# Attention pipeline: gain-scaling of transposed queries and keys gathered on one engine, and the softmax normalisation moved to a later trip

A Trainium2 kernel in raw Bass, reviewed for correctness before it was run.

## The reference

~~~python
import jax, jax.numpy as jnp
from jax import lax
import numpy as np
D_MODEL = 1024
BATCH = 1
SEQ = 256
DEPTH = 2
CHUNK = 64
N_EVEN = (DEPTH + 1) // 2
N_ODD = DEPTH // 2
EPS = 1e-6
NEG_INF = -1e30
HEAD_DIM = 64
A_HEADS = 8
A_KV_HEADS = 2
A_GROUP = A_HEADS // A_KV_HEADS
A_WINDOW = 128
A_WIN_CHUNKS = A_WINDOW // CHUNK
B_HEADS = 8
B_LEFT_CHUNKS = 8
B_MAX_REL = 256
A_Q_W = A_HEADS * HEAD_DIM
A_KV_W = A_KV_HEADS * HEAD_DIM
B_W = B_HEADS * HEAD_DIM
IN_W = A_Q_W + 2 * A_KV_W + 3 * B_W
IN_SPLITS = [A_Q_W, A_Q_W + A_KV_W, A_Q_W + 2 * A_KV_W, A_Q_W + 2 * A_KV_W + B_W, A_Q_W + 2 * A_KV_W + 2 * B_W]
MIX_W = A_Q_W + B_W
C_HEADS = 16
C_Q_LORA = 384
C_KV_LORA = 256
C_NOPE = 64
C_ROPE = 32
C_QK = C_NOPE + C_ROPE
C_V = 64
ROPE_THETA = 10000.0
Q_BLOCK = 128
D_FF = 2816
N_EXPERTS = 8
TOP_K = 2
EXPERT_FF = 3584
kernel_name = "hybrid_chunk_causal_swa_u2_mla_moe"
def rms_norm(x, g):
    xf = x.astype(jnp.float32)
    y = xf * lax.rsqrt(jnp.mean(xf * xf, axis=-1, keepdims=True) + EPS)
    return (y * g.astype(jnp.float32)).astype(x.dtype)
def swiglu(h, w_gate, w_up, w_down):
    return (jax.nn.silu(h @ w_gate) * (h @ w_up)) @ w_down
def alibi_slopes(n):
    return jnp.asarray(2.0 ** (-8.0 * np.arange(1, n + 1) / n), dtype=jnp.float32)
def band_indices(n_chunks, back):
    band = (back + 1) * CHUNK
    idx = jnp.arange(n_chunks)[:, None] * CHUNK - back * CHUNK + jnp.arange(band)[None, :]
    return jnp.maximum(idx, 0), idx >= 0
def mixer_a(q, k, v, q_gain, k_gain, sinks):
    b, s = q.shape[:2]
    nc = s // CHUNK
    band = A_WIN_CHUNKS * CHUNK
    q = rms_norm(q, q_gain)
    k = rms_norm(k, k_gain)
    idx, valid = band_indices(nc, A_WIN_CHUNKS - 1)
    kb = jnp.take(k, idx, axis=1)
    vb = jnp.take(v, idx, axis=1)
    qc = q.reshape(b, nc, CHUNK, A_KV_HEADS, A_GROUP, HEAD_DIM)
    sc = jnp.einsum("bcikgd,bcjkd->bckgij", qc, kb).astype(jnp.float32) * (HEAD_DIM ** -0.5)
    dist = jnp.abs(jnp.arange(CHUNK)[:, None] - jnp.arange(band)[None, :] + (band - CHUNK)).astype(jnp.float32)
    slopes = alibi_slopes(A_HEADS).reshape(A_KV_HEADS, A_GROUP)
    sc = sc - slopes[:, :, None, None] * dist
    sc = jnp.where(valid[None, :, None, None, None, :], sc, NEG_INF)
    sink = sinks.astype(jnp.float32).reshape(A_KV_HEADS, A_GROUP)[:, :, None, None]
    m = jnp.maximum(jnp.max(sc, axis=-1, keepdims=True), sink)
    p = jnp.exp(sc - m)
    p = (p / (jnp.sum(p, axis=-1, keepdims=True) + jnp.exp(sink - m))).astype(v.dtype)
    o = jnp.einsum("bckgij,bcjkd->bcikgd", p, vb)
    return o.reshape(b, s, A_HEADS * HEAD_DIM)
def mixer_b(q, k, v, q_gain, k_gain, rel_bias):
    b, s = q.shape[:2]
    nc = s // CHUNK
    band = (B_LEFT_CHUNKS + 1) * CHUNK
    q = rms_norm(q, q_gain)
    k = rms_norm(k, k_gain)
    idx, valid = band_indices(nc, B_LEFT_CHUNKS)
    kb = jnp.take(k, idx, axis=1)
    vb = jnp.take(v, idx, axis=1)
    qc = q.reshape(b, nc, CHUNK, B_HEADS, HEAD_DIM)
    sc = jnp.einsum("bcihd,bcjhd->bchij", qc, kb).astype(jnp.float32) * (HEAD_DIM ** -0.5)
    rel = jnp.arange(CHUNK)[:, None] - jnp.arange(band)[None, :] + (band - CHUNK)
    rel = jnp.clip(rel, -B_MAX_REL, B_MAX_REL) + B_MAX_REL
    sc = sc + rel_bias.astype(jnp.float32)[:, rel]
    sc = jnp.where(valid[None, :, None, None, :], sc, NEG_INF)
    p = jax.nn.softmax(sc, axis=-1).astype(v.dtype)
    o = jnp.einsum("bchij,bcjhd->bcihd", p, vb)
    return o.reshape(b, s, B_HEADS * HEAD_DIM)
def rope_tables(s):
    pos = jnp.arange(s, dtype=jnp.float32)
    inv_freq = 1.0 / (ROPE_THETA ** (jnp.arange(0, C_ROPE, 2, dtype=jnp.float32) / C_ROPE))
    ang = pos[:, None] * inv_freq[None, :]
    ang = jnp.concatenate([ang, ang], axis=-1)
    return jnp.cos(ang), jnp.sin(ang)
def apply_rope(x, cos, sin):
    half = x.shape[-1] // 2
    rot = jnp.concatenate([-x[..., half:], x[..., :half]], axis=-1)
    return (x.astype(jnp.float32) * cos[None, :, None, :] + rot.astype(jnp.float32) * sin[None, :, None, :]).astype(x.dtype)
def mixer_c(h, w_dq, q_a_gain, w_uq, w_dkv, kv_a_gain, w_ukv, q_gain, k_gain, w_o):
    b, s, _ = h.shape
    cq = rms_norm(h @ w_dq, q_a_gain)
    q = (cq @ w_uq).reshape(b, s, C_HEADS, C_QK)
    ckv_kr = h @ w_dkv
    ckv = rms_norm(ckv_kr[..., :C_KV_LORA], kv_a_gain)
    k_rope = ckv_kr[..., C_KV_LORA:]
    kv = (ckv @ w_ukv).reshape(b, s, C_HEADS, C_NOPE + C_V)
    k_nope, v = kv[..., :C_NOPE], kv[..., C_NOPE:]
    k = jnp.concatenate([k_nope, jnp.broadcast_to(k_rope[:, :, None, :], (b, s, C_HEADS, C_ROPE))], axis=-1)
    q = rms_norm(q, q_gain)
    k = rms_norm(k, k_gain)
    cos, sin = rope_tables(s)
    q = jnp.concatenate([q[..., :C_NOPE], apply_rope(q[..., C_NOPE:], cos, sin)], axis=-1)
    k = jnp.concatenate([k[..., :C_NOPE], apply_rope(k[..., C_NOPE:], cos, sin)], axis=-1)
    nb = s // Q_BLOCK
    q_blocks = q.reshape(b, nb, Q_BLOCK, C_HEADS, C_QK).transpose(1, 0, 2, 3, 4)
    key_chunk = jnp.arange(s) // CHUNK
    scale = C_QK ** -0.5
    def block(args):
        qb, blk = args
        sc = jnp.einsum("bqhd,bkhd->bhqk", qb, k).astype(jnp.float32) * scale
        q_chunk = (blk * Q_BLOCK + jnp.arange(Q_BLOCK)) // CHUNK
        mask = key_chunk[None, :] <= q_chunk[:, None]
        sc = jnp.where(mask[None, None], sc, NEG_INF)
        p = jax.nn.softmax(sc, axis=-1).astype(v.dtype)
        return jnp.einsum("bhqk,bkhd->bqhd", p, v)
    o = lax.map(block, (q_blocks, jnp.arange(nb)))
    o = o.transpose(1, 0, 2, 3, 4).reshape(b, s, C_HEADS * C_V)
    return o @ w_o
def moe_swiglu(h, router, e_gate, e_up, e_down):
    b, s, d = h.shape
    xt = h.reshape(b * s, d)
    logits = (xt @ router).astype(jnp.float32)
    top_vals, top_idx = lax.top_k(logits, TOP_K)
    w = jax.nn.softmax(top_vals, axis=-1)
    gates = jnp.einsum("nk,nke->ne", w, jax.nn.one_hot(top_idx, N_EXPERTS, dtype=jnp.float32)).astype(h.dtype)
    out = jnp.zeros_like(xt)
    for e in range(N_EXPERTS):
        out = out + gates[:, e:e + 1] * swiglu(xt, e_gate[e], e_up[e], e_down[e])
    return out.reshape(b, s, d)
def setup_inputs(seed: int = 0) -> dict:
    key = jax.random.key(seed)
    ks = iter(jax.random.split(key, 32))
    def w(shape, fan_in):
        return jax.random.normal(next(ks), shape, jnp.float32) * (fan_in ** -0.5)
    def gain(shape):
        return 1.0 + 0.02 * jax.random.normal(next(ks), shape, jnp.float32)
    return {
        "x": jax.random.normal(next(ks), (BATCH, SEQ, D_MODEL), jnp.float32),
        "ev_attn_norm": gain((N_EVEN, D_MODEL)),
        "ev_w_in": w((N_EVEN, D_MODEL, IN_W), D_MODEL),
        "ev_a_q_norm": gain((N_EVEN, HEAD_DIM)),
        "ev_a_k_norm": gain((N_EVEN, HEAD_DIM)),
        "ev_a_sinks": 0.5 * jax.random.normal(next(ks), (N_EVEN, A_HEADS), jnp.float32),
        "ev_b_q_norm": gain((N_EVEN, HEAD_DIM)),
        "ev_b_k_norm": gain((N_EVEN, HEAD_DIM)),
        "ev_b_rel_bias": 0.1 * jax.random.normal(next(ks), (N_EVEN, B_HEADS, 2 * B_MAX_REL + 1), jnp.float32),
        "ev_w_out": w((N_EVEN, MIX_W, D_MODEL), MIX_W),
        "ev_ffn_norm": gain((N_EVEN, D_MODEL)),
        "ev_w_gate": w((N_EVEN, D_MODEL, D_FF), D_MODEL),
        "ev_w_up": w((N_EVEN, D_MODEL, D_FF), D_MODEL),
        "ev_w_down": w((N_EVEN, D_FF, D_MODEL), D_FF),
        "od_attn_norm": gain((N_ODD, D_MODEL)),
        "od_w_dq": w((N_ODD, D_MODEL, C_Q_LORA), D_MODEL),
        "od_q_a_norm": gain((N_ODD, C_Q_LORA)),
        "od_w_uq": w((N_ODD, C_Q_LORA, C_HEADS * C_QK), C_Q_LORA),
        "od_w_dkv": w((N_ODD, D_MODEL, C_KV_LORA + C_ROPE), D_MODEL),
        "od_kv_a_norm": gain((N_ODD, C_KV_LORA)),
        "od_w_ukv": w((N_ODD, C_KV_LORA, C_HEADS * (C_NOPE + C_V)), C_KV_LORA),
        "od_q_norm": gain((N_ODD, C_QK)),
        "od_k_norm": gain((N_ODD, C_QK)),
        "od_w_o": w((N_ODD, C_HEADS * C_V, D_MODEL), C_HEADS * C_V),
        "od_ffn_norm": gain((N_ODD, D_MODEL)),
        "od_router": w((N_ODD, D_MODEL, N_EXPERTS), D_MODEL),
        "od_e_gate": w((N_ODD, N_EXPERTS, D_MODEL, EXPERT_FF), D_MODEL),
        "od_e_up": w((N_ODD, N_EXPERTS, D_MODEL, EXPERT_FF), D_MODEL),
        "od_e_down": w((N_ODD, N_EXPERTS, EXPERT_FF, D_MODEL), EXPERT_FF),
    }
def reference(x, ev_attn_norm, ev_w_in, ev_a_q_norm, ev_a_k_norm, ev_a_sinks, ev_b_q_norm, ev_b_k_norm,
              ev_b_rel_bias, ev_w_out, ev_ffn_norm, ev_w_gate, ev_w_up, ev_w_down,
              od_attn_norm, od_w_dq, od_q_a_norm, od_w_uq, od_w_dkv, od_kv_a_norm, od_w_ukv,
              od_q_norm, od_k_norm, od_w_o, od_ffn_norm, od_router, od_e_gate, od_e_up, od_e_down):
    b, s, _ = x.shape
    for layer in range(DEPTH):
        i = layer // 2
        if layer % 2 == 0:
            h = rms_norm(x, ev_attn_norm[i])
            proj = h @ ev_w_in[i]
            a_q, a_k, a_v, b_q, b_k, b_v = jnp.split(proj, IN_SPLITS, axis=-1)
            out_a = mixer_a(a_q.reshape(b, s, A_HEADS, HEAD_DIM),
                            a_k.reshape(b, s, A_KV_HEADS, HEAD_DIM),
                            a_v.reshape(b, s, A_KV_HEADS, HEAD_DIM),
                            ev_a_q_norm[i], ev_a_k_norm[i], ev_a_sinks[i])
            out_b = mixer_b(b_q.reshape(b, s, B_HEADS, HEAD_DIM),
                            b_k.reshape(b, s, B_HEADS, HEAD_DIM),
                            b_v.reshape(b, s, B_HEADS, HEAD_DIM),
                            ev_b_q_norm[i], ev_b_k_norm[i], ev_b_rel_bias[i])
            x = x + jnp.concatenate([out_a, out_b], axis=-1) @ ev_w_out[i]
            h = rms_norm(x, ev_ffn_norm[i])
            x = x + swiglu(h, ev_w_gate[i], ev_w_up[i], ev_w_down[i])
        else:
            h = rms_norm(x, od_attn_norm[i])
            x = x + mixer_c(h, od_w_dq[i], od_q_a_norm[i], od_w_uq[i], od_w_dkv[i], od_kv_a_norm[i],
                            od_w_ukv[i], od_q_norm[i], od_k_norm[i], od_w_o[i])
            h = rms_norm(x, od_ffn_norm[i])
            x = x + moe_swiglu(h, od_router[i], od_e_gate[i], od_e_up[i], od_e_down[i])
    return x
_drawn_inputs = setup_inputs
def setup_inputs(seed=0):
    import zlib
    import numpy as np
    out = dict(_drawn_inputs(seed))
    spreads = {}
    factors = {'ev_attn_norm': 4.529,
     'ev_a_k_norm': 3.171,
     'ev_a_sinks': 5.145,
     'ev_b_q_norm': 7.709,
     'ev_b_k_norm': 3.019,
     'od_q_a_norm': 4.307,
     'od_kv_a_norm': 8.0,
     'od_q_norm': 4.085,
     'od_k_norm': 4.319,
     'od_ffn_norm': 8.0}
    for name, (base, spread) in spreads.items():
        noise = np.random.default_rng([zlib.crc32(name.encode()), seed]).standard_normal(out[name].shape)
        drawn = base * np.exp(spread * noise) if base else spread * noise
        out[name] = __import__('jax').numpy.asarray(drawn.astype(out[name].dtype))
    for name, factor in factors.items():
        out[name] = (out[name] * factor).astype(out[name].dtype)
    return out
~~~

## The kernel before

This version passed the check below.

Parts that the change does not touch are left out, as marked.

~~~python
from contextlib import ExitStack
import numpy as np
import concourse.bass as bass
from concourse import mybir
ALU = mybir.AluOpType
ACT = mybir.ActivationFunctionType
AX = mybir.AxisListType
F32 = mybir.dt.float32
F32R = mybir.dt.float32r
I32 = mybir.dt.int32
P = 128
D = 1024
KD = D // P
SEQ = 256
TB = SEQ // P
CHUNK = 64
EPS = 1e-6
NEG = -1e30
HD = 64
A_HEADS, A_KV, B_HEADS = 8, 2, 8
IN_W = 2304
MAX_REL = 256
C_HEADS, C_NOPE, C_ROPE, C_V = 16, 64, 32, 64
C_QK = C_NOPE + C_ROPE
Q_LORA, KV_LORA = 384, 256
D_FF = 2816
N_EXP = 8
E_FF = 3584
CAP = 128
OVER = 3
SLOTS = N_EXP + OVER
NW = 512
RING = 7
PIECE = KD * NW
SPLITS = 4
QUARTER = PIECE // 4
LEAD = SPLITS
HEADS0 = A_HEADS + B_HEADS
HEADS = HEADS0 + C_HEADS
KBUFS = 4
LANES = 128 + 256
A_Q, A_K, A_V, B_Q, B_K, B_V = 0, 512, 640, 768, 1280, 1792
C_ID, C_TRI, C_IOTA, C_DIST, C_MASK, C_ROT = 0, 128, 256, 384, 768, 1152
C_ALL = C_ROT + TB * 2 * C_ROPE
# ... lines 45 to 63 left out
def plan(w, last):
    pieces, quarters = [], []
    def add(stage, src, nk, n, place, kind="", c=0):
        per = 2 if n <= NW else 1
        first = len(quarters)
# ... lines 69 to 106 left out
def trunk(nc, a, out, last=4):
# ... lines 108 to 112 left out
    NQ = len(quarters)
    order = expert_order()
    EQ = 4 * len(order)
    NCH = E_FF // NW
# ... lines 117 to 121 left out
    with ExitStack() as ctx:
        def sb(name, shape, dt=F32):
            return ctx.enter_context(nc.sbuf_tensor(name, shape, dt))
        def sem(name):
            return ctx.enter_context(nc.semaphore(name))
# ... lines 127 to 130 left out
        h = sb("h", [P, TB, D])
        hT_hi = sb("hT_hi", [P, KD, SEQ], F32R)
        hT_lo = sb("hT_lo", [P, KD, SEQ], F32R)
        aT_hi = sb("aT_hi", [P, 5, SEQ], F32R)
        aT_lo = sb("aT_lo", [P, 5, SEQ], F32R)
        gs = sb("gs", [P, TB, NW])
        act_t = sb("act_t", [P, TB, NW])
# ... lines 138 to 140 left out
        g_rows = sb("g_rows", [35, P])
        g_cols = sb("g_cols", [P, 35])
        gq = sb("gq", [P, C_QK])
        gk = sb("gk", [P, C_QK])
        sinks = sb("sinks", [P, A_HEADS])
        eps = sb("eps", [P, 1])
        ss = sb("ss", [P, 66])
# ... lines 148 to 156 left out
        G_QA, G_KVA, G_AQ, G_AK, G_BQ, G_BK, G_CQ, G_CK = 24, 27, 29, 30, 31, 32, 33, 34
# ... lines 158 to 164 left out
        acf = act_t[:, :, :].rearrange("p t n -> p (t n)")
        qkT = hf[:, 0:1024].rearrange("p (b n) -> p b n", b=2)
        sc = hf[:, 1024:1024 + 2 * LANES].rearrange("p (b n) -> p b n", b=2)
        pn = gsf[:, 0:2 * LANES].rearrange("p (b n) -> p b n", b=2)
# ... lines 169 to 174 left out
        bank = [ctx.enter_context(nc.psum_tensor(f"bank{i}", [P, NW], F32)) for i in range(8)]
# ... lines 176 to 179 left out
        x_loaded = sem("x_loaded")
        consts_loaded = sem("consts_loaded")
        rows_cleared = sem("rows_cleared")
        rows_loaded = sem("rows_loaded")
        gains_loaded = sem("gains_loaded")
        ones_set = sem("ones_set")
        gains_turned = sem("gains_turned")
        gain_cols_ready = sem("gain_cols_ready")
        act_step = sem("act_step")
        dve_step = sem("dve_step")
        norm_sqrt = sem("norm_sqrt")
        rinv_ready = sem("rinv_ready")
        h_ready_dve = sem("h_ready_dve")
        h_ready_act = sem("h_ready_act")
        hT_turned = sem("hT_turned")
        hT_hi_ready = sem("hT_hi_ready")
        hT_lo_ready = sem("hT_lo_ready")
        copied_act = sem("copied_act")
        copied_dve = sem("copied_dve")
        x_added = sem("x_added")
        squared = sem("squared")
        head_ss = sem("head_ss")
        head_sqrt = sem("head_sqrt")
        head_rinv = sem("head_rinv")
        normed_dve = sem("normed_dve")
        normed_pool = sem("normed_pool")
        braw_loaded = sem("braw_loaded")
        bias_ready = sem("bias_ready")
        k_ready = sem("k_ready")
        qk_turned = sem("qk_turned")
        qT_ready = sem("qT_ready")
        kT_ready = sem("kT_ready")
        scored = sem("scored")
        max_ready = sem("max_ready")
        exp_ready = sem("exp_ready")
        p_ready = sem("p_ready")
        p_turned = sem("p_turned")
        pT_ready = sem("pT_ready")
        pv_done = sem("pv_done")
        o_hi = sem("o_hi")
        o_lo = sem("o_lo")
        silu_ready = sem("silu_ready")
        hidden_ready = sem("hidden_ready")
        hidden_turned = sem("hidden_turned")
        aT_hi_ready = sem("aT_hi_ready")
        aT_lo_ready = sem("aT_lo_ready")
        lat_ss = sem("lat_ss")
        lat_rinv = sem("lat_rinv")
        lat_ready = sem("lat_ready")
        lat_turned = sem("lat_turned")
        lat_hi = sem("lat_hi")
        lat_lo = sem("lat_lo")
        stored = sem("stored")
        lin = []
        na = nd = 0
        for s in ("in", "out", "dq", "dkv", "uq", "ukv", "o"):
            for j, n in enumerate(stage_pieces(s)):
                add = s in ("out", "o")
                na, nd = na + (not add), nd + (not add)
                lin.append(dict(stage=s, piece=n, j=j, n=pieces[n]["n"], add=add, na=na, nd=nd))
        dest = {"in": lambda t, j, n: proj[:, t, j * NW:j * NW + n], "dq": lambda t, j, n: lat[:, t, :],
                "dkv": lambda t, j, n: lkv[:, t, :], "uq": lambda t, j, n: qc[:, t, j * NW:j * NW + n],
                "ukv": lambda t, j, n: kv[:, t, j * NW:j * NW + n]}
        stage_lin = lambda s: [(i, c) for i, c in enumerate(lin) if c["stage"] == s]
        def sources(g):
            if g < A_HEADS:
                kvh = g // (A_HEADS // A_KV)
                return (lambda t: proj[:, t, A_Q + g * HD:A_Q + (g + 1) * HD],
                        lambda t: proj[:, t, A_K + kvh * HD:A_K + (kvh + 1) * HD],
                        lambda t: proj[:, t, A_V + kvh * HD:A_V + (kvh + 1) * HD], HD)
            if g < HEADS0:
                b = g - A_HEADS
                return (lambda t: proj[:, t, B_Q + b * HD:B_Q + (b + 1) * HD],
                        lambda t: proj[:, t, B_K + b * HD:B_K + (b + 1) * HD],
                        lambda t: proj[:, t, B_V + b * HD:B_V + (b + 1) * HD], HD)
            c = g - HEADS0
            return (lambda t: qc[:, t, c * C_QK:(c + 1) * C_QK],
                    lambda t: kbuf[:, g % KBUFS, t, :],
                    lambda t: kv[:, t, c * 128 + C_NOPE:(c + 1) * 128], C_QK)
        def o_place(dst, g):
            m = g % HEADS0
            r = 64 * (m % 2)
            return dst[r:r + 64, m // 2, :]
        def o_psum(g):
            r = 64 * (g % 2)
            return bank[6 + g % 2][r:r + 64, 0:SEQ]
        if last >= 4:
            route = sb("route", [P, 16, TB * N_EXP])
# ... lines 268 to 301 left out
        X_ADDS = {0: 0, 1: 4, 2: 8, 3: 12}
        block = ctx.enter_context(nc.Block())
        @block.sync
        def _(sp):
# ... lines 306 to 320 left out
            for n, p in enumerate(pieces):
# ... lines 322 to 324 left out
                if p["stage"] == "ffn" and p["place"] >= 5 and all(pieces[m]["stage"] != "ffn" for m in before):
                    sp.wait_ge(pv_done, HEADS0)
                dst = ring[:, p["place"], 0:p["nk"] * p["n"]].rearrange("p (k n) -> p k n", k=p["nk"])
                sp.dma_start(dst, p["src"]).then_inc(arrived[p["place"]], 16)
            if last >= 4:
                def load(e, i, kind, c):
# ... lines 331 to 336 left out
                    dst = ring[:, i % RING, :].rearrange("p (k n) -> p k n", k=src.shape[1])
                    sp.dma_start(dst, src).then_inc(arrived[i % RING], 16)
                for i, (kind, c) in enumerate(order):
                    if i < RING:
# ... lines 341 to 463 left out
        def _(pe):
            def three(dst, hi, lo, whi, wlo, first, final):
                pe.matmul(dst, hi, whi, start=first, stop=False)
                pe.matmul(dst, lo, whi, start=False, stop=False)
                return pe.matmul(dst, hi, wlo, start=False, stop=final)
            def product(q, dst, s_hi, s_lo):
                n, k0, kn = quarters[q]
                p = pieces[n]
                pe.wait_ge(lo_ready, q + 1)
                for k in range(k0, k0 + kn):
                    for t in range(TB):
                        for o in range(0, p["n"], NW):
                            m = min(NW, p["n"] - o)
                            at = (k - k0) * p["n"] + o
                            mm = three(dst(t, o // NW)[:, 0:m], s_hi(k, t), s_lo(k, t),
                                       w_hi[:, q % SPLITS, at:at + m], w_lo[:, q % SPLITS, at:at + m],
                                       *flags(p, k))
                mm.then_inc(quarter_used, 1)
# ... lines 482 to 489 left out
            def turn_norm(n):
                pe.wait_ge(h_ready_dve, n + 1)
                pe.wait_ge(h_ready_act, n + 1)
                for b in range(4):
                    for kk in range(2):
                        for t in range(TB):
                            k = 2 * b + kk
                            at = kk * SEQ + t * P
                            mm = pe.transpose(bank[b][:, at:at + P], h[:, t, k * P:(k + 1) * P], ident)
                    mm.then_inc(hT_turned, 1)
            def projection(stage, s_hi, s_lo):
                for i, c in stage_lin(stage):
                    if i >= 2:
                        prev = lin[i - 2]
                        pe.wait_ge(copied_act, prev["na"])
                        pe.wait_ge(copied_dve, prev["nd"])
                    p = pieces[c["piece"]]
                    for q in range(p["q0"], p["q1"]):
                        product(q, lambda t, half: bank[4 + 2 * (i % 2) + t], s_hi, s_lo)
            def attention(g0, g1):
                for i in range(g0, g1 + 4):
                    if i < g1:
                        qs, ks, _, w = sources(i)
                        if i >= HEADS0:
                            pe.wait_ge(k_ready, i - HEADS0 + 1)
                        for j, src in enumerate((qs(0), qs(1), ks(0), ks(1))):
                            mm = pe.transpose(bank[i % 2][0:w, j * P:(j + 1) * P], src, ident)
                        mm.then_inc(qk_turned, 1)
                    j = i - 1
                    if g0 <= j < g1:
                        w = sources(j)[3]
                        pe.wait_ge(kT_ready, j + 1)
                        if j >= 2:
                            pe.wait_ge(max_ready, j - 1)
                        s = bank[2 + j % 2]
                        buf = qkT[0:w, j % 2, :]
                        pe.matmul(s[:, 0:P], buf[:, 0:P], buf[:, SEQ:SEQ + P], start=True, stop=True)
                        pe.matmul(s[:, P:LANES], buf[:, P:SEQ], buf[:, SEQ:2 * SEQ], start=True, stop=True)\
                          .then_inc(scored, 1)
                    j = i - 3
                    if g0 <= j < g1:
                        pe.wait_ge(p_ready, j + 1)
                        for m in range(3):
                            mm = pe.transpose(bank[4 + j % 2][:, m * P:(m + 1) * P],
                                              pn[:, j % 2, m * P:(m + 1) * P], ident)
                        mm.then_inc(p_turned, 1)
                    j = i - 4
                    if g0 <= j < g1:
                        vs = sources(j)[2]
                        pe.wait_ge(pT_ready, j + 1)
                        if j >= 2:
                            pe.wait_ge(o_lo, j - 1)
                        o = o_psum(j)
                        pe.matmul(o, vs(0), pT[:, j % 2, 0:SEQ], start=True, stop=False)
                        pe.matmul(o[:, P:SEQ], vs(1), pT[:, j % 2, SEQ:LANES], start=False, stop=True)\
                          .then_inc(pv_done, 1)
            def ffn():
                chunks = max(pieces[n]["c"] for n in stage_pieces("ffn")) + 1
                width = [min(NW, D_FF - c * NW) for c in range(chunks)]
                def turn(c):
                    pe.wait_ge(hidden_ready, c + 1)
                    for b in range(width[c] // P):
                        for t in range(TB):
                            at = (b % 2) * SEQ + t * P
                            mm = pe.transpose(bank[2 * (c % 2) + b // 2][:, at:at + P],
                                              act_t[:, t, b * P:(b + 1) * P], ident)
                    mm.then_inc(hidden_turned, 1)
                for n in stage_pieces("ffn"):
# ... lines 558 to 568 left out
                    for q in range(p["q0"], p["q1"]):
                        if p["kind"] == "down":
                            product(q, lambda t, half: bank[4 + 2 * t + half], sT(aT_hi), sT(aT_lo))
                        else:
                            product(q, lambda t, half: bank[base + t], sT(hT_hi), sT(hT_lo))
                    if p["kind"] == "up" and c == 0 or p["kind"] == "down" and c < chunks - 2:
                        turn(c if p["kind"] == "up" else c + 1)
            pe.wait_ge(consts_loaded, 16)
            pe.wait_ge(gains_loaded, 16 * 11)
# ... lines 578 to 582 left out
            pe.wait_ge(normed_pool, 1)
            attention(0, HEADS0)
            pe.wait_ge(o_lo, HEADS0)
            projection("out", sT(hT_hi), sT(hT_lo))
            if last >= 2:
# ... lines 588 to 590 left out
            if last >= 3:
# ... lines 592 to 596 left out
                for k in range(5):
                    for t in range(TB):
                        src = lat[:, t, k * P:(k + 1) * P] if k < 3 else lkv[:, t, (k - 3) * P:(k - 2) * P]
                        mm = pe.transpose(bank[k // 2][:, (k % 2) * SEQ + t * P:(k % 2) * SEQ + (t + 1) * P],
                                          src, ident)
                mm.then_inc(lat_turned, 1)
                pe.wait_ge(lat_lo, 5)
# ... lines 604 to 612 left out
        def experts_act(act, norm):
# ... lines 614 to 635 left out
            with act.Fori(0, slots) as s:
                def split(q):
# ... lines 638 to 642 left out
                    act.activation(w_hi[:, (NQ + q) % SPLITS, :], ring[:, i % RING, j * QUARTER:(j + 1) * QUARTER],
                                   ACT.Copy).then_inc(hi_ready, 1)
                def turned(c):
                    act.wait_ge(e_turned, s * NCH + (c + 1))
                    act.activation(aT_hi[:, 0:4, c % 2 * CAP:(c % 2 + 1) * CAP], bank[6 + c % 2][:, :].rearrange("p (a n) -> p a n", a=4),
                                   ACT.Copy).then_inc(e_aT_hi, 1)
                for i, (kind, c) in enumerate(order):
                    for j in range(4):
# ... lines 651 to 661 left out
                act.wait_ge(quarter_used, s * EQ + (NQ + EQ))
                act.activation(y[:, 0:NW], bank[4][:, :], ACT.Copy).then_inc(y_act, 1)
        @block.scalar
        def _(act):
            for dst, keys in ((bias0, P), (bias1, 2 * P)):
                src = bass.AP(a["ev_b_rel_bias"].tensor, MAX_REL + 1 - P,
                              [[1, P], [2 * MAX_REL + 1, B_HEADS], [1, keys]])
                act.dma_start(dst, src).then_inc(braw_loaded, 16)
            act.dma_start(sinks[:, :], a["ev_a_sinks"].to_broadcast([P, A_HEADS])).then_inc(rows_loaded, 16)
            act.dma_start(gq[:, :], a["od_q_norm"].to_broadcast([P, C_QK])).then_inc(rows_loaded, 16)
            act.dma_start(gk[:, :], a["od_k_norm"].to_broadcast([P, C_QK])).then_inc(rows_loaded, 16)
# ... lines 673 to 678 left out
            def split_to(q1):
                while split[0] < min(q1, NQ):
# ... lines 681 to 687 left out
                    m = kn * p["n"]
                    at = k0 * p["n"]
                    act.activation(w_hi[:, q % SPLITS, 0:m], ring[:, p["place"], at:at + m], ACT.Copy)\
                       .then_inc(hi_ready, 1)
                    split[0] += 1
            def norm(n):
                if n == 0:
                    act.wait_ge(x_loaded, 16)
                    act.wait_ge(ones_set, 1)
                else:
                    act.wait_ge(x_added, X_ADDS[n])
                for t in range(TB):
                    last_ = act.activation(h[:, t, :], xres[:, t, :], ACT.Square, accum_out=ss[:, t:t + 1])
                link(last_)
                act.activation(rt[:, 0:TB], ss[:, 0:TB], ACT.Sqrt, bias=eps[:, 0:1], scale=1.0 / D)\
                   .then_inc(norm_sqrt, 1)
                if n < 3:
                    act.wait_ge(rinv_ready, n + 1)
                    act.activation(h[:, 1, :], xres[:, 1, :], ACT.Copy, scale=rinv[:, 1:2])\
                       .then_inc(h_ready_act, 1)
                    if n == 0:
                        act.wait_ge(gain_cols_ready, 1)
                for k in range(KD):
                    if k % 2 == 0:
                        act.wait_ge(hT_turned, 4 * n + k // 2 + 1)
                    src = bank[k // 2][:, (k % 2) * SEQ:(k % 2 + 1) * SEQ]
                    gain = 1.0 if n == 3 else g_cols[:, g_fwd[n] + k:g_fwd[n] + k + 1]
                    act.activation(hT_hi[:, k, :], src, ACT.Copy, scale=gain).then_inc(hT_hi_ready, 1)
            def projection(stage):
                for i, c in stage_lin(stage):
                    p = pieces[c["piece"]]
                    for q in range(p["q0"], p["q1"]):
                        split_to(q + LEAD)
                    if not c["add"]:
                        act.wait_ge(quarter_used, p["q1"])
                        act.activation(dest[stage](0, c["j"], c["n"]), bank[4 + 2 * (i % 2)][:, 0:c["n"]],
                                       ACT.Copy).then_inc(copied_act, 1)
            def attention(g0, g1):
                act.wait_ge(rows_loaded, 48)
                for i in range(g0, g1 + 4):
                    j = i - 2
                    if g0 <= j < g1:
                        act.wait_ge(max_ready, j + 1)
                        b = j % 2
                        act.activation(sc[:, b, 0:P], sc[:, b, 0:P], ACT.Exp, bias=nmax[:, b, 0:1],
                                       accum_out=esum[:, b, 0:1])
                        e = act.activation(sc[:, b, P:LANES], sc[:, b, P:LANES], ACT.Exp, bias=nmax[:, b, 1:2],
                                           accum_out=esum[:, b, 1:2])
                        if j < A_HEADS:
                            e = act.activation(esum[:, b, 2:4], nmax[:, b, 0:2], ACT.Exp,
                                               bias=sinks[:, j:j + 1])
                        e.then_inc(exp_ready, 1)
                    if i < g1:
                        w = sources(i)[3]
                        act.wait_ge(qk_turned, i + 1)
                        col = G_AQ if i < A_HEADS else G_BQ if i < HEADS0 else G_CQ
                        gain = g_cols[0:w, col:col + 1]
                        act.activation(qkT[0:w, i % 2, 0:SEQ], bank[i % 2][0:w, 0:SEQ], ACT.Copy, scale=gain)\
                           .then_inc(qT_ready, 1)
                    j = i - 3
                    if g0 <= j < g1:
                        act.wait_ge(p_turned, j + 1)
                        act.activation(pT[:, j % 2, :], bank[4 + j % 2][:, 0:LANES], ACT.Copy)\
                           .then_inc(pT_ready, 1)
                    j = i - 4
                    if g0 <= j < g1:
                        act.wait_ge(pv_done, j + 1)
                        act.activation(o_place(hT_hi, j), o_psum(j), ACT.Copy).then_inc(o_hi, 1)
            def ffn():
                for n in stage_pieces("ffn"):
                    p = pieces[n]
                    c = p["c"]
                    if p["kind"] == "down" and p["q1"] == pieces[stage_pieces("ffn")[-1]]["q1"]:
                        turned(c)
                    for q in range(p["q0"], p["q1"]):
                        split_to(q + LEAD)
                    if p["kind"] == "gate":
                        act.wait_ge(quarter_used, p["q1"])
                        for t in range(TB):
                            s = act.activation(gs[:, t, 0:p["n"]], bank[2 * (c % 2) + t][:, 0:p["n"]], ACT.Silu)
                        s.then_inc(silu_ready, 1)
                    if p["kind"] == "up" and c == 0 or p["kind"] == "down" and c < ffn_chunks - 2:
                        turned(c if p["kind"] == "up" else c + 1)
            ffn_chunks = (D_FF + NW - 1) // NW
            def turned(c):
                act.wait_ge(hidden_turned, c + 1)
                for m in range(min(NW, D_FF - c * NW) // (2 * P)):
                    o = act.activation(aT_hi[:, 2 * m:2 * m + 2, :].rearrange("p a n -> p (a n)"),
                                       bank[2 * (c % 2) + m][:, :], ACT.Copy)
                o.then_inc(aT_hi_ready, 1)
            norm(0)
# ... lines 779 to 781 left out
            for t in range(TB):
                j0, j1 = (hf[:, 0:640], hf[:, 640:1664]) if t == 0 else (gsf[:, 0:640], y[:, 0:1024])
                act.activation(j0, proj[:, t, 0:A_V], ACT.Square).then_inc(squared, 1)
                act.activation(j1, proj[:, t, B_Q:B_V], ACT.Square).then_inc(squared, 1)
            act.wait_ge(head_ss, 1)
            act.activation(rt[:, 0:52], ss[:, 0:52], ACT.Sqrt, bias=eps[:, 0:1], scale=1.0 / HD)\
               .then_inc(head_sqrt, 1)
            attention(0, HEADS0)
            projection("out")
            if last >= 2:
                norm(1)
                ffn()
            if last >= 3:
# ... lines 795 to 799 left out
                for t in range(TB):
# ... lines 801 to 803 left out
                    link(act.activation(hf[:, 0:C_ROPE], lkv[:, t, KV_LORA:], ACT.Square,
                                        accum_out=ss[:, 64 + t:65 + t]))
                act.activation(rt[:, 2:4], ss[:, 2:4], ACT.Sqrt, bias=eps[:, 0:1], scale=1.0 / Q_LORA)
                act.activation(rt[:, 4:6], ss[:, 4:6], ACT.Sqrt, bias=eps[:, 0:1], scale=1.0 / KV_LORA)\
                   .then_inc(lat_ss, 1)
                act.wait_ge(lat_turned, 1)
                for k in range(5):
                    col = G_QA + k
                    act.activation(aT_hi[:, k, :], bank[k // 2][:, (k % 2) * SEQ:(k % 2 + 1) * SEQ], ACT.Copy,
                                   scale=g_cols[:, col:col + 1]).then_inc(lat_hi, 1)
                projection("uq")
                projection("ukv")
# ... lines 816 to 825 left out
                act.wait_ge(head_ss, 3)
                act.activation(rt[:, 0:64], ss[:, 0:64], ACT.Sqrt, bias=eps[:, 0:1], scale=1.0 / C_QK)\
                   .then_inc(head_sqrt, 1)
                attention(HEADS0, HEADS)
# ... lines 830 to 832 left out
        def experts_dve(dve, norm, link):
            R = lambda i: route[:, i, :].rearrange("p (t e) -> p t e", e=N_EXP)
# ... lines 835 to 910 left out
            with dve.Fori(0, slots) as s:
# ... lines 912 to 931 left out
                for i, (kind, c) in enumerate(order):
# ... lines 933 to 942 left out
                    if kind == "gate" and c == 0:
                        dve.wait_ge(weight_turned, s + 1)
                        dve.tensor_copy(wT, bank[7][:, 0:SEQ].rearrange("p (t n) -> p t n", t=TB))\
                           .then_inc(wT_ready, 1)
                    if kind == "up" and c == NCH - 1:
# ... lines 948 to 958 left out
        def _(dve):
# ... lines 960 to 965 left out
            def split_to(q1):
                while split[0] < min(q1, NQ):
# ... lines 968 to 970 left out
                    m = kn * p["n"]
                    at = k0 * p["n"]
                    dve.wait_ge(hi_ready, q + 1)
                    dve.tensor_tensor(w_lo[:, q % SPLITS, 0:m], ring[:, p["place"], at:at + m],
                                      w_hi[:, q % SPLITS, 0:m].bitcast(F32), ALU.subtract).then_inc(lo_ready, 1)
                    split[0] += 1
            def norm(n):
# ... lines 978 to 980 left out
                if n < 3:
                    dve.tensor_scalar(h[:, 0, :], xres[:, 0, :], rinv[:, 0:1], None, ALU.mult)\
                       .then_inc(h_ready_dve, 1)
                else:
                    dve.wait_ge(gain_row_loaded, 32)
                    for t in range(TB):
# ... lines 987 to 989 left out
                if n == 0:
                    dve.wait_ge(gains_turned, 1)
                    link(dve.tensor_copy(g_cols[:, :], bank[7][:, 0:35]))
                    dve.tensor_scalar(g_cols[:, G_AQ:G_AQ + 1], g_cols[:, G_AQ:G_AQ + 1], HD ** -0.5, None, ALU.mult)
                    dve.tensor_scalar(g_cols[:, G_BQ:G_BQ + 1], g_cols[:, G_BQ:G_BQ + 1], HD ** -0.5, None, ALU.mult)\
                       .then_inc(gain_cols_ready, 1)
                    dve.wait_ge(gain_cols_ready, 1)
                for k in range(KD):
                    dve.wait_ge(hT_hi_ready, KD * n + 2 * (k // 2) + 2)
                    src = bank[k // 2][:, (k % 2) * SEQ:(k % 2 + 1) * SEQ]
                    hi = hT_hi[:, k, :].bitcast(F32)
                    if n == 3:
                        o = dve.tensor_tensor(hT_lo[:, k, :], src, hi, ALU.subtract)
                    else:
                        o = dve.scalar_tensor_tensor(hT_lo[:, k, :], src, g_cols[:, g_fwd[n] + k:g_fwd[n] + k + 1],
                                                     hi, ALU.mult, ALU.subtract)
                    o.then_inc(hT_lo_ready, 1)
            def projection(stage):
                for i, c in stage_lin(stage):
                    p = pieces[c["piece"]]
                    for q in range(p["q0"], p["q1"]):
                        split_to(q + LEAD)
                    dve.wait_ge(quarter_used, p["q1"])
                    if not c["add"]:
                        dve.tensor_copy(dest[stage](1, c["j"], c["n"]), bank[5 + 2 * (i % 2)][:, 0:c["n"]])\
                           .then_inc(copied_dve, 1)
                    else:
                        for t in range(TB):
                            xs = xres[:, t, c["j"] * NW:(c["j"] + 1) * NW]
                            dve.tensor_tensor(xs, xs, bank[4 + 2 * (i % 2) + t][:, :], ALU.add).then_inc(x_added, 1)
            def attention(g0, g1):
                dve.wait_ge(rows_loaded, 48)
                for i in range(g0, g1 + 4):
                    j = i - 2
                    if g0 <= j < g1:
                        b = j % 2
                        dve.wait_ge(exp_ready, j + 1)
                        if j >= 2:
                            dve.wait_ge(p_turned, j - 1)
                        if j < A_HEADS:
                            link(dve.tensor_tensor(esum[:, b, 0:2], esum[:, b, 0:2], esum[:, b, 2:4], ALU.add))
                        link(dve.reciprocal(den[:, b, :], esum[:, b, 0:2]))
                        dve.tensor_scalar(pn[:, b, 0:P], sc[:, b, 0:P], den[:, b, 0:1], None, ALU.mult)
                        dve.tensor_scalar(pn[:, b, P:LANES], sc[:, b, P:LANES], den[:, b, 1:2], None, ALU.mult)\
                           .then_inc(p_ready, 1)
                    if i < g1:
                        w = sources(i)[3]
                        dve.wait_ge(qT_ready, i + 1)
                        src, dst = bank[i % 2][0:w, SEQ:2 * SEQ], qkT[0:w, i % 2, SEQ:2 * SEQ]
                        col = G_AK if i < A_HEADS else G_BK if i < HEADS0 else G_CK
                        dve.tensor_scalar(dst, src, g_cols[0:w, col:col + 1], None, ALU.mult).then_inc(kT_ready, 1)
                    j = i - 1
                    if g0 <= j < g1:
                        b = j % 2
                        dve.wait_ge(scored, j + 1)
                        s = bank[2 + b][:, 0:LANES]
                        if j < A_HEADS:
                            o = dve.scalar_tensor_tensor(sc[:, b, :], cst[:, C_DIST:C_DIST + LANES],
                                                         2.0 ** (-8.0 * (j + 1) / A_HEADS), s, ALU.mult, ALU.add)
                        elif j < HEADS0:
                            dve.wait_ge(bias_ready, 1)
                            hb = j - A_HEADS
                            dve.tensor_tensor(sc[:, b, 0:P], s[:, 0:P], bias0[:, hb, ::-1], ALU.add)
                            o = dve.tensor_tensor(sc[:, b, P:], s[:, P:], bias1[:, hb, ::-1], ALU.add)
                        else:
                            o = dve.scalar_tensor_tensor(sc[:, b, :], s, C_QK ** -0.5,
                                                         cst[:, C_MASK:C_MASK + LANES], ALU.mult, ALU.add)
                        link(o)
                        dve.tensor_reduce(mx[:, b, 0:1], sc[:, b, 0:P], AX.X, ALU.max)
                        link(dve.tensor_reduce(mx[:, b, 1:2], sc[:, b, P:LANES], AX.X, ALU.max))
                        if j < A_HEADS:
                            link(dve.tensor_scalar(mx[:, b, :], mx[:, b, :], sinks[:, j:j + 1], None, ALU.max))
                        dve.tensor_scalar(nmax[:, b, 0:2], mx[:, b, :], -1.0, None, ALU.mult).then_inc(max_ready, 1)
                    j = i - 4
                    if g0 <= j < g1:
                        dve.wait_ge(o_hi, j + 1)
                        dve.tensor_tensor(o_place(hT_lo, j), o_psum(j), o_place(hT_hi, j).bitcast(F32),
                                          ALU.subtract).then_inc(o_lo, 1)
            ffn_chunks = (D_FF + NW - 1) // NW
            def turned(c):
                dve.wait_ge(aT_hi_ready, c + 1)
# ... lines 1071 to 1075 left out
            def ffn():
                for n in stage_pieces("ffn"):
# ... lines 1078 to 1090 left out
                    if p["kind"] == "up" and c == 0 or p["kind"] == "down" and c < ffn_chunks - 2:
                        turned(c if p["kind"] == "up" else c + 1)
                dve.wait_ge(quarter_used, p["q1"])
                for t in range(TB):
# ... lines 1095 to 1103 left out
            for t in range(TB):
                j0, j1 = (hf[:, 0:640], hf[:, 640:1664]) if t == 0 else (gsf[:, 0:640], y[:, 0:1024])
                dve.wait_ge(squared, 2 * t + 1)
                dve.tensor_reduce(ss[:, 26 * t:26 * t + 10], j0.rearrange("p (h n) -> p h n", n=HD), AX.X, ALU.add)
# ... lines 1108 to 1117 left out
            o.then_inc(normed_dve, 1)
            attention(0, HEADS0)
            projection("out")
            if last >= 2:
                norm(1)
                ffn()
            if last >= 3:
# ... lines 1125 to 1154 left out
                for t in range(TB):
# ... lines 1156 to 1161 left out
                    dve.tensor_scalar(ss[:, 32 + 16 * t:48 + 16 * t], ss[:, 32 + 16 * t:48 + 16 * t],
                                      ss[:, 64 + t:65 + t], None, ALU.add).then_inc(head_ss, 1)
                dve.wait_ge(head_sqrt, 2)
                dve.reciprocal(rinv[:, 0:64], rt[:, 0:64]).then_inc(head_rinv, 1)
# ... lines 1166 to 1191 left out
        def _(pool):
# ... lines 1193 to 1204 left out
            if last >= 3:
                def make_k(c):
                    if c >= KBUFS:
                        pool.wait_ge(qk_turned, HEADS0 + c - KBUFS + 1)
                    b = (HEADS0 + c) % KBUFS
                    for t in range(TB):
# ... lines 1211 to 1225 left out
_INS = ["x", "ev_attn_norm", "ev_w_in", "ev_a_q_norm", "ev_a_k_norm", "ev_a_sinks", "ev_b_q_norm", "ev_b_k_norm",
# ... lines 1227 to 1229 left out
def kernel(**inputs):
# ... lines 1231 to 1236 left out
    for name, v in given.items():
        arrays[f"in_{name}_dram"] = v
        args[name] = nc.dram_tensor(f"in_{name}_dram", v.shape, mybir.dt.from_np(v.dtype), kind="ExternalInput").ap()
    out = nc.dram_tensor("out_0_dram", (1, SEQ, D), F32, kind="ExternalOutput").ap()
# ... lines 1241 to 1244 left out
~~~

## The change

The change rebalances the software-pipelined attention loop between ScalarE and VectorE. ScalarE now evacuates both halves of the transposed query/key bank, with their gains, at the head of each trip. One semaphore, `qkT_ready`, replaces the `qT_ready` to `kT_ready` chain. VectorE drops the key copy and normalises head `i - 3` instead of `i - 2`, so it no longer waits on an exponential issued in the same trip and the score matmul can start earlier.

~~~diff
--- before.py
+++ after.py
@@ -206,10 +206,9 @@
         braw_loaded = sem("braw_loaded")
         bias_ready = sem("bias_ready")
         k_ready = sem("k_ready")
         qk_turned = sem("qk_turned")
-        qT_ready = sem("qT_ready")
-        kT_ready = sem("kT_ready")
+        qkT_ready = sem("qkT_ready")
         scored = sem("scored")
         max_ready = sem("max_ready")
         exp_ready = sem("exp_ready")
         p_ready = sem("p_ready")
@@ -517,9 +516,9 @@
                         mm.then_inc(qk_turned, 1)
                     j = i - 1
                     if g0 <= j < g1:
                         w = sources(j)[3]
-                        pe.wait_ge(kT_ready, j + 1)
+                        pe.wait_ge(qkT_ready, j + 1)
                         if j >= 2:
                             pe.wait_ge(max_ready, j - 1)
                         s = bank[2 + j % 2]
                         buf = qkT[0:w, j % 2, :]
@@ -724,8 +723,17 @@
                                        ACT.Copy).then_inc(copied_act, 1)
             def attention(g0, g1):
                 act.wait_ge(rows_loaded, 48)
                 for i in range(g0, g1 + 4):
+                    if i < g1:
+                        w = sources(i)[3]
+                        q_col, k_col = ((G_AQ, G_AK) if i < A_HEADS else (G_BQ, G_BK) if i < HEADS0
+                                        else (G_CQ, G_CK))
+                        act.wait_ge(qk_turned, i + 1)
+                        for at, col in ((0, q_col), (SEQ, k_col)):
+                            o = act.activation(qkT[0:w, i % 2, at:at + SEQ], bank[i % 2][0:w, at:at + SEQ],
+                                               ACT.Copy, scale=g_cols[0:w, col:col + 1])
+                        o.then_inc(qkT_ready, 1)
                     j = i - 2
                     if g0 <= j < g1:
                         act.wait_ge(max_ready, j + 1)
                         b = j % 2
@@ -736,15 +744,8 @@
                         if j < A_HEADS:
                             e = act.activation(esum[:, b, 2:4], nmax[:, b, 0:2], ACT.Exp,
                                                bias=sinks[:, j:j + 1])
                         e.then_inc(exp_ready, 1)
-                    if i < g1:
-                        w = sources(i)[3]
-                        act.wait_ge(qk_turned, i + 1)
-                        col = G_AQ if i < A_HEADS else G_BQ if i < HEADS0 else G_CQ
-                        gain = g_cols[0:w, col:col + 1]
-                        act.activation(qkT[0:w, i % 2, 0:SEQ], bank[i % 2][0:w, 0:SEQ], ACT.Copy, scale=gain)\
-                           .then_inc(qT_ready, 1)
                     j = i - 3
                     if g0 <= j < g1:
                         act.wait_ge(p_turned, j + 1)
                         act.activation(pT[:, j % 2, :], bank[4 + j % 2][:, 0:LANES], ACT.Copy)\
@@ -1019,9 +1020,9 @@
                             dve.tensor_tensor(xs, xs, bank[4 + 2 * (i % 2) + t][:, :], ALU.add).then_inc(x_added, 1)
             def attention(g0, g1):
                 dve.wait_ge(rows_loaded, 48)
                 for i in range(g0, g1 + 4):
-                    j = i - 2
+                    j = i - 3
                     if g0 <= j < g1:
                         b = j % 2
                         dve.wait_ge(exp_ready, j + 1)
                         if j >= 2:
@@ -1031,14 +1032,8 @@
                         link(dve.reciprocal(den[:, b, :], esum[:, b, 0:2]))
                         dve.tensor_scalar(pn[:, b, 0:P], sc[:, b, 0:P], den[:, b, 0:1], None, ALU.mult)
                         dve.tensor_scalar(pn[:, b, P:LANES], sc[:, b, P:LANES], den[:, b, 1:2], None, ALU.mult)\
                            .then_inc(p_ready, 1)
-                    if i < g1:
-                        w = sources(i)[3]
-                        dve.wait_ge(qT_ready, i + 1)
-                        src, dst = bank[i % 2][0:w, SEQ:2 * SEQ], qkT[0:w, i % 2, SEQ:2 * SEQ]
-                        col = G_AK if i < A_HEADS else G_BK if i < HEADS0 else G_CK
-                        dve.tensor_scalar(dst, src, g_cols[0:w, col:col + 1], None, ALU.mult).then_inc(kT_ready, 1)
                     j = i - 1
                     if g0 <= j < g1:
                         b = j % 2
                         dve.wait_ge(scored, j + 1)
~~~

## The check

The check is the build for the chip, then a run in the instruction-level simulator with its race detector on. The run must end, and the outputs must be finite and agree with the reference within bounds. The ways it can end:

A. it passes
B. a data race: two accesses to the same memory (SBUF, PSUM or DRAM) that nothing orders, a PSUM bank conflict among them
C. a semaphore race: a wait that different increments can meet, or an increment or clear that is not ordered with a wait and can change what the wait sees
D. deadlock or hang: instructions wait on each other for ever, whether the build finds the cycle, the simulator stops, or the run times out
E. NaN or inf turns up in an output or on the way
F. wrong values: finite, but they differ from the reference by more than the check allows
G. a read of memory that was never written or still holds another tile's data, or an access out of bounds
H. the build refuses the kernel: no space, an operand or instruction that the hardware rules do not allow, or a check of the builder such as low-precision accumulation
I. the chip stops the program with an error

## The review, before the run

Notation for trip i. PE runs T(i), S(i-1), PT(i-3), PV(i-4). ScalarE runs QK(i), E(i-2), the pT copy (i-3), o_hi(i-4). VectorE runs N(i-3), SM(i-1), o_lo(i-4).

**`sc`, two buffers (least trusted).** SM(j) writes `sc[j%2]` in trip j+1, E(j) rewrites it in j+2, and N(j) now reads it in j+3. SM(j+2) writes the same buffer in that same trip j+3, after N(j).
- E(j) against SM(j+2) is closed, because N(j) first executes `dve.wait_ge(exp_ready, j + 1)`.
- N(j)'s read against SM(j+2)'s write is ordered only by VectorE program order. The wait between them, `dve.wait_ge(scored, j + 1)`, does not cover N: S(j+2) depends on `max_ready` for head j, which precedes N(j).
- Previously a `link` of the intervening head stood between the two.
- This is a write after a read on one in-order engine. The Trainium skill, page "VectorE: DVE Perf Modes", reports stale same-engine reads after writes, and says the next op starts only when the pipe has emptied. A later write should therefore not overtake an earlier read. A detector that demanded a semaphore here too would report a race.

**`qkT`.** QK(i) overwrites the buffer S(i-2) reads. The old order put the `max_ready` wait before this write; now only `act.wait_ge(qk_turned, i + 1)` stands. PE issues S(i-2) in trip i-1, before T(i), and matmuls complete in order, so that count covers the read. The key half moves from VectorE to ScalarE. Its earlier use as square scratch is drained by the `head_ss` waits (1 and 3) ahead of each attention call.

**Banks 0 and 1.** T(i) overwrites what QK(i-2) read. In trip i-1 PE waited `qkT_ready >= i-1`. The increment is on the second activation, so both reads are done. One reader engine remains.

**`esum`, `nmax`, `mx`, `den`.**
- E(j+2) rewrites `esum` after `max_ready >= j+3`, whose increment follows N(j) on VectorE.
- SM(j+2) rewrites `nmax` after N(j) has waited for E(j).
- `mx` and `den` stay inside VectorE, with links between uses.

**`pn`, `pT`, banks 2 to 7.**
- N(j) waits `p_turned >= j-1` before reusing `pn`.
- S(j) waits `max_ready >= j-1` for its score bank.
- The p-transpose bank is released by the `pT_ready` wait in the previous trip.
- The output bank is still guarded by `o_lo`.

**Counts.** `qkT_ready` rises once per head: 16 in the first call, 32 after the second. PE waits `j + 1` with the global head index, so the second call starts at 17. `p_ready` also rises once per head. N's last head, g1-1, falls at i = g1+2, inside `range(g0, g1 + 4)`. Each counter has one producer.

**Deadlock.**
- PE trip i needs QK(i-1) and pT(i-4) from ScalarE trip i-1, SM(i-3) from VectorE trip i-2, and N(i-3) from VectorE trip i.
- N(i-3) needs E(i-3) from ScalarE trip i-1. SM(i-1) needs S(i-1), which PE issues before PT(i-3).
- ScalarE trip i needs T(i), SM(i-2) from VectorE trip i-1, then PT(i-3) and PV(i-4).
- VectorE's final o_lo(i-4) needs ScalarE's o_hi(i-4) of the same trip, which needs nothing later. No cycle appears.
- For the last 16 heads T(i) also waits `k_ready`. Pool waits for a `qk_turned` four heads back, so that closes.

**Gains and numerics.** The columns `G_AK`, `G_BK` and `G_CK` are loaded by the single `g_cols` copy before `gain_cols_ready`, for which ScalarE waits in `norm(0)`. A Copy with a per-partition scale was already used for queries, on the same partitions and dtype. The multiplication is the same.

**Build.** The shown uses of both removed semaphores are all replaced, and no space is added.

Chances: A 0.73, B 0.18, C 0.01, D 0.03, E 0.01, F 0.02, G 0.01, H 0.01, I 0.00.

Forecast: A

## The result

The version failed with a data race.

~~~text
RaceCondition: Single-core race (core 0)
WRITE(h) without proper synchronization with prior op READ(h) which is DVE instruction #63, but this WRITE is only synchronized with DVE instructions through #62.
Prior Instruction I-5171 : DVE TensorScalarPtr wait:S[dve_step]>=9 out=[dt.float32@gs_set:[[1024, 128], [1, 128]]] in=[dt.float32@h_set+1024:[[2048, 128], [1, 128]], dt.float32@den_set:[[4, 128], [1, 1]]] op0=AluOpType.mult reverse0=False op1=AluOpType.bypass reverse1=False apply_transpose=False is_tensor_scalar_addr=False is_scalar_tensor_tensor=False is_tensor_tensor_scan=False negate_second_output=False 
Current Instruction I-5174 : DVE TensorScalarPtr wait:S[scored]>=3 out=[dt.float32@h_set+1024:[[2048, 128], [1, 384]]] in=[dt.float32@cst_set+384:[[1280, 128], [1, 384]], 0.125, dt.float32@bank2_set:[[512, 128], [1, 384]]] op0=AluOpType.mult reverse0=False op1=AluOpType.add reverse1=False apply_transpose=False is_tensor_scalar_addr=False is_scalar_tensor_tensor=True is_tensor_tensor_scan=False negate_second_output=False  update:S[dve_step]++1
~~~

## The repair

A later version passed the same check. Against the failing version:

~~~diff
--- before.py
+++ after.py
@@ -1030,18 +1030,20 @@
                         if j < A_HEADS:
                             link(dve.tensor_tensor(esum[:, b, 0:2], esum[:, b, 0:2], esum[:, b, 2:4], ALU.add))
                         link(dve.reciprocal(den[:, b, :], esum[:, b, 0:2]))
                         dve.tensor_scalar(pn[:, b, 0:P], sc[:, b, 0:P], den[:, b, 0:1], None, ALU.mult)
                         dve.tensor_scalar(pn[:, b, P:LANES], sc[:, b, P:LANES], den[:, b, 1:2], None, ALU.mult)\
                            .then_inc(p_ready, 1)
                     j = i - 1
                     if g0 <= j < g1:
                         b = j % 2
+                        if j >= 2:
+                            dve.wait_ge(p_ready, j - 1)
                         dve.wait_ge(scored, j + 1)
                         s = bank[2 + b][:, 0:LANES]
                         if j < A_HEADS:
                             o = dve.scalar_tensor_tensor(sc[:, b, :], cst[:, C_DIST:C_DIST + LANES],
                                                          2.0 ** (-8.0 * (j + 1) / A_HEADS), s, ALU.mult, ALU.add)
                         elif j < HEADS0:
                             dve.wait_ge(bias_ready, 1)
                             hb = j - A_HEADS
                             dve.tensor_tensor(sc[:, b, 0:P], s[:, 0:P], bias0[:, hb, ::-1], ALU.add)
~~~

## Why

**The two accesses.** The tool's instructions can be placed from their operands. The current one has the scalar `0.125`, the wait `S[scored]>=3` and the input `bank2_set`.

In the code that is `dve.scalar_tensor_tensor(sc[:, b, :], ...)` with `2.0 ** (-8.0 * (j + 1) / A_HEADS)`. The value 2^-3 gives j = 2, `scored` at `j + 1` = 3 agrees, and `bank[2 + b]` with b = 0 is `bank2`. It runs in trip i = 3 and writes 384 columns of `h` from 1024, which is `sc[:, 0, :]`.

The prior one reads 128 columns from `h_set+1024`, takes its scalar from `den_set` and writes `gs_set`. That is `dve.tensor_scalar(pn[:, b, 0:P], sc[:, b, 0:P], den[:, b, 0:1], ...)`. After the change VectorE normalises `j = i - 3`, so in trip 3 it is head 0, also with b = 0.

**Why nothing orders them.** Normalisation and score write now touch the same `sc` half in one trip, heads j and j + 2.
- The last self-synchronisation before the write is the `link` on `reciprocal`, and it stands ahead of the read. The prior instruction's `wait:S[dve_step]>=9` fits that link, and so does "only synchronized with DVE instructions through #62". The read itself is #63.
- After it come the two `pn` multiplications. The second increments `p_ready`, but VectorE's `attention` does not wait for that semaphore in this version.
- The one wait between this read and this write is `dve.wait_ge(scored, j + 1)`. PE issues the score matmul of head `i - 1` before it waits for `p_ready` of head `i - 3` in the same trip, so `scored` at 3 does not imply that head 0 has been normalised.

**Why the earlier version passed.** Normalisation then ran at `i - 2`. Head 0 was normalised in trip 2, followed there by the linked score operations of head 1. In trip 3 head 1's linked `reciprocal` came next, and only then did head 2 write `sc`. Links on later VectorE instructions covered the read. Moving the normalisation by one trip took that cover away.

**The repair.** It adds `dve.wait_ge(p_ready, j - 1)` for `j >= 2`, and nothing else.
- `p_ready` rises once per head in global head order. Count j - 1 is therefore the completion of head j - 2's normalisation, the previous reader of that half. For j = 2 the wait is for 1.
- The increment sits on the second multiplication, so the wait covers both reads, columns 0:P and P:LANES.
- It stands ahead of all three forms of the score write, so it covers the A, B and C heads.
- The awaited increment comes earlier in VectorE's own order, so no cycle is added.

The wait is a real completion order between the read and the overwrite, so it cures the missing order and does more than silence the check. The move of the key half to ScalarE and the merged `qkT_ready` are left unchanged by the repair, which passed, and have no part in the fault.

**Not settled.** The message names one pair. The second multiplication's read is equally unordered by the code, but no message shows it. Whether a `link` on the first or second multiplication, in place of the wait, would pass is not run.

## On a chip

Whether a chip would be harmed is not shown. The Trainium skill's "VectorE: DVE Perf Modes" measures stale same-engine reads after writes with no semaphore between, and says an instruction that is not held starts before the pipe has drained; it reports no measurement of a later write overtaking an earlier read. The missing order is in the code, but damage to `sc` on silicon rests on nothing shown.

## The review in hindsight

The review found the exact pair: N(j)'s read against SM(j+2)'s write, "ordered only by VectorE program order", with the former `link` gone and `scored` rightly shown not to cover it. It also said that a detector demanding a semaphore there would report a race, yet it gave B only 0.18 and chose A.

The step that led to A is "A later write should therefore not overtake an earlier read." It took from the skill page that the next op starts only when the pipe has emptied. The same page says that an op which is not held starts earlier, and that the drain is not a data-visibility fence. The check asks whether anything orders two accesses, not whether the engine is likely to get them right.

The kernel's own style pointed the same way. VectorE waits for its own increment in `dve.wait_ge(gain_cols_ready, 1)`, and dependent VectorE operations in the loop carry `link`. Those are reads after writes, but program order alone was not being relied on there, and the new pair had neither.

## What to carry to other kernels

When a stage of a software pipeline moves by a trip, recount for each double buffer which reader and which next writer now share a trip, even when both run on one engine. This race detector did not accept program order on VectorE as ordering a write after a read; a completed semaphore wait or link that covers the read, or an explicit drain, has to lie between them. A link that belongs to an intervening head can be cover that a buffer depends on, so list what each removed or moved stage was incidentally ordering.
